# A change to a kernel

A Trainium2 kernel in raw Bass. Each change is traced through the code before it is run; then its result is given, and at the end why.

## The inputs

From the reference program:

~~~python
D_MODEL = 1024
BATCH = 1
SEQ = 1024
DEPTH = 1
PLE_DIM = 256
GRID_W = 64
H_DIFF = 4
DH_DIFF = 64
DV_DIFF = 2 * DH_DIFF
H_NA = 8
DH_NA = 64
WIN_R = 8
WIN_C = 16
N_BUCKETS = 32
MAX_DIST = 128
Q_BLOCK = 128
W_A = H_DIFF * DV_DIFF
W_B = H_NA * DH_NA
D_MIX = W_A + W_B
SPLITS = (
    2 * H_DIFF * DH_DIFF,
    2 * H_DIFF * DH_DIFF,
    W_A,
    W_A,
    W_B,
    W_B,
    W_B,
    W_B,
)
D_IN = sum(SPLITS)
EPS = 1e-6
NEG = -1e30
_first_inputs = first_inputs
_narrow_inputs = first_inputs
DEPTH_2 = 2
SSM_GROUP = 16
N_GROUPS = D_MODEL // SSM_GROUP
SSM_STATE = 64
DT_MIN = 1e-3
DT_MAX = 1e-1
N_HEADS = 8
QK_NOPE = 128
QK_ROPE = 64
V_HEAD = 128
Q_LORA = 384
KV_LORA = 256
ROPE_THETA = 10000.0
SM_SCALE = (QK_NOPE + QK_ROPE) ** -0.5
NEG_INF = -1e30
D_FF = 4 * D_MODEL
N_A_LAYERS = DEPTH_2 // 2
N_B_LAYERS = DEPTH_2 - N_A_LAYERS
DN_ALPHA = (2 * DEPTH_2) ** 0.25
DN_BETA = (8 * DEPTH_2) ** -0.25
LN_EPS = 1e-5
RMS_EPS = 1e-6
_drawn_inputs = setup_inputs
def setup_inputs(seed=0):
    out = dict(first_inputs(seed))
    for name, value in second_inputs(seed + 1).items():
        if name != "x":
            out[name + "_2"] = value
    return out
def setup_inputs(seed=0):
    import zlib
    import numpy as np
    out = dict(_drawn_inputs(seed))
    spreads = {}
    factors = {'ssm_lam_re_2': 8.0,
     'ssm_lam_im_2': 2.829,
     'ssm_log_dt_2': 2.872,
     'ssm_b_re_2': 3.937,
     'ssm_b_im_2': 3.941,
     'ssm_c_re_2': 4.003,
     'ssm_c_im_2': 3.935,
     'kv_norm_g_2': 8.0,
     'q_norm_g_2': 8.0}
    for name, (base, spread) in spreads.items():
        noise = np.random.default_rng([zlib.crc32(name.encode()), seed]).standard_normal(out[name].shape)
        drawn = base * np.exp(spread * noise) if base else spread * noise
        out[name] = __import__('jax').numpy.asarray(drawn.astype(out[name].dtype))
    for name, factor in factors.items():
        out[name] = (out[name] * factor).astype(out[name].dtype)
    return out
~~~

## The kernel

This version passes the check below. Parts that the changes do not touch are left out, as marked.

~~~python
from contextlib import ExitStack
import numpy as np
import concourse.bass as bass
from concourse import mybir
F32 = mybir.dt.float32
F32R = mybir.dt.float32r
I32 = mybir.dt.int32
ALU = mybir.AluOpType
ACT = mybir.ActivationFunctionType
AX_X = mybir.AxisListType.X
P = 128
SEQ = 1024
D = 1024
NT = SEQ // P
KT = D // P
HALF = 512
# ... lines 17 to 21 left out
H_DIFF, DH = 4, 64
# ... lines 23 to 26 left out
N_GROUPS, GCH, NST = 64, 16, 64
# ... lines 28 to 30 left out
N_HEADS, NOPE, ROPE, VH = 8, 128, 64, 128
Q_LORA, KV_LORA = 384, 256
SM_SCALE = float((NOPE + ROPE) ** -0.5)
D_FF = 4096
FB = 256
# ... lines 36 to 46 left out
        self.hi, self.lo = hi, lo
    def at(self, *idx):
        return Pair(self.hi[idx], self.lo[idx])
def f32(ap):
    return ap.bitcast(F32)
def mm3(nc, out, a, b, start, stop):
    nc.tensor.matmul(out, a.hi, b.hi, start=start, stop=False)
    nc.tensor.matmul(out, a.hi, b.lo, start=False, stop=False)
    return nc.tensor.matmul(out, a.lo, b.hi, start=False, stop=stop)
# ... lines 56 to 58 left out
        self.ps = ctx.enter_context(nc.psum_tensor("banks", [P, 8, HALF], F32))
# ... lines 60 to 70 left out
def sems(nc, ctx, prefix, names):
    made = [nc.alloc_semaphore(name=f"{prefix}_{n}") for n in names.split()]
    USED.extend(made)
    return made
# ... lines 75 to 116 left out
class RowNorm:
    def __init__(self, nc, chip, tag, gain, shift, x, dst=None, banks=(4, 5, 6, 7)):
        self.nc, self.chip, self.x, self.dst, self.banks = nc, chip, x, dst, banks
        self.params = gain, shift
        self.gtile = chip.at("gain", 196, [P, D])
        self.btile = chip.at("shift", 200, [P, D])
# ... lines 123 to 125 left out
        (self.landed, self.half, self.aggr, self.var, self.cen, self.root, self.scaled, self.done, self.turned,
         self.hi, self.lo, self.again, self.stored) = sems(
            nc, None, tag, "landed half aggr var cen root scaled done turned hi lo again stored")
    def load(self, sp):
        for dst, src in zip((self.gtile, self.btile), self.params):
            sp.dma_start(dst[:, :], row_bcast(src)).then_inc(self.landed, 16)
    def centre(self, dve, j, src=None):
        v, x = self.nc.vector, self.x
        src = x[:, j, :] if src is None else src
        if j == 0:
            dve.wait_ge(self.landed, 32)
# ... lines 137 to 144 left out
        v.scalar_tensor_tensor(x[:, j, :], src, self.mv[:, j, 0:1], self.gtile[:, :],
                               ALU.subtract, ALU.mult).then_inc(self.cen, 1)
    def take_root(self, pool, j):
        pool.wait_ge(self.var, j + 1)
        self.nc.gpsimd.tensor_tensor(self.rstd[:, j:j + 1], self.rstd[:, j:j + 1], self.chip.neghalf[:, :],
                                     ALU.pow).then_inc(self.root, 1)
    def shift(self, pool, j):
        pool.wait_ge(self.scaled, j + 1)
        self.nc.gpsimd.tensor_tensor(self.x[:, j, :], self.x[:, j, :], self.btile[:, :], ALU.add).then_inc(self.done, 1)
    def finish(self, dve, j):
        dve.wait_ge(self.root, j + 1)
# ... lines 156 to 158 left out
    def root_and_shift(self, pool, j):
        self.take_root(pool, j)
        self.shift(pool, j)
    def scale(self, act, j):
        act.wait_ge(self.root, j + 1)
        act.wait_ge(self.cen, j + 1)
        self.nc.scalar.activation(self.x[:, j, :], self.x[:, j, :], ACT.Copy,
                                  scale=self.rstd[:, j:j + 1]).then_inc(self.scaled, 1)
# ... lines 167 to 170 left out
    def turn(self, pe, j):
        pe.wait_ge(self.done, j + 1)
        if j >= 2:
            pe.wait_ge(self.lo, 2 * j - 2)
        for q in range(2):
            for k in range(4):
                last = self.nc.tensor.transpose(self.bank(j, q)[:, k * P:(k + 1) * P],
                                                self.x[:, j, (4 * q + k) * P:(4 * q + k + 1) * P], self.chip.ident[:, :])
            last.then_inc(self.turned, 1)
    def high_parts(self, act, j):
        for q in range(2):
            act.wait_ge(self.turned, 2 * j + q + 1)
            self.nc.scalar.activation(self.view(self.dst.hi, j, q), self.bank(j, q).rearrange("p (k c) -> p k c", k=4),
                                      ACT.Copy).then_inc(self.hi, 1)
    def rescale(self, act, j):
        act.wait_ge(self.turned, 2 * j + 2)
        self.nc.scalar.mul(self.x[:, j, :], self.x[:, j, :], ALPHA).then_inc(self.again, 1)
    def low_parts(self, dve, j):
        for q in range(2):
            dve.wait_ge(self.hi, 2 * j + q + 1)
            self.nc.vector.tensor_tensor(self.view(self.dst.lo, j, q), self.bank(j, q).rearrange("p (k c) -> p k c", k=4),
                                         f32(self.view(self.dst.hi, j, q)), ALU.subtract).then_inc(self.lo, 1)
def token_rows(t, h, j):
    return t[:, bass.ds(h, 1), :].rearrange("p a (r c) -> p (a c) r", r=NT)[:, j * (P // NT):(j + 1) * (P // NT), :]
class Stream:
    def __init__(self, nc, chip, ctx, tag, kb, kt, cols, sources, per=1):
        self.nc, self.kt, self.cols, self.sources, self.per = nc, kt, cols, sources, per
        size = 4 * kt * cols / KB
        raw, *bufs = kb if isinstance(kb, tuple) else (kb, kb + size, kb + 3 * size)
        self.raw = chip.at(tag + "_raw", raw, [P, kt, cols])
        self.bufs = [chip.pair(f"{tag}_buf{b}", at, [P, kt, cols]) for b, at in enumerate(bufs)]
        self.landed, self.hi, self.split, self.held = sems(nc, ctx, tag, "landed hi split held")
        self.begun = False
    def load(self, eng, n, first=False):
        if not first:
            eng.wait_ge(self.split, n)
        for dst, src in self.sources(self.raw, n):
            eng.dma_start(dst, src).then_inc(self.landed, 16)
# ... lines 209 to 213 left out
    def first_hi(self, act):
        act.wait_ge(self.landed, 16 * self.per)
        self.nc.scalar.activation(self.bufs[0].hi[:, :, :], self.raw[:, :, :], ACT.Copy).then_inc(self.hi, 1)
    def first_lo(self, dve):
        dve.wait_ge(self.hi, 1)
        self.nc.vector.tensor_tensor(self.bufs[0].lo[:, :, :], self.raw[:, :, :], f32(self.bufs[0].hi[:, :, :]),
                                     ALU.subtract).then_inc(self.split, 1)
    def do_split(self, pool, n, b, done=None):
        nc, buf = self.nc, self.bufs[b]
        pool.wait_ge(self.landed, (n + 1) * (16 * self.per))
        if done:
            pool.wait_ge(done[0], done[1])
# ... lines 226 to 233 stand in the diff
            with pool.Fori(0, chunks // 2 - 1) as i:
                for b in range(2):
                    self.do_split(pool, i * 2 + (2 + b), b, (done, i * (2 * units) + (1 + b) * units))
class InPlaceStream:
    def __init__(self, nc, chip, tag, kbs, kt, cols, sources, per):
        self.nc, self.sources, self.per = nc, sources, per
        size = 4 * kt * cols / KB
        self.bufs = [chip.pair(f"{tag}_buf{b}", kb, [P, kt, cols]) for b, kb in enumerate(kbs)]
        self.raws = [chip.at(f"{tag}_raw{b}", kb + size, [P, kt, cols]) for b, kb in enumerate(kbs)]
        self.landed, self.hi, self.split = sems(nc, None, tag, "landed hi split")
        self.begun = False
    def load(self, eng, n, first=False):
        if not first:
            eng.wait_ge(self.landed, 16 * self.per * n)
        for dst, src in self.sources(self.raws[n % 2], n):
            eng.dma_start(dst, src).then_inc(self.landed, 16)
    def first_hi(self, act):
        act.wait_ge(self.landed, 16 * self.per)
        self.nc.scalar.activation(self.bufs[0].hi[:, :, :], self.raws[0][:, :, :], ACT.Copy).then_inc(self.hi, 1)
    def first_lo(self, dve):
        dve.wait_ge(self.hi, 1)
        self.nc.vector.tensor_tensor(self.bufs[0].lo[:, :, :], self.raws[0][:, :, :], f32(self.bufs[0].hi[:, :, :]),
                                     ALU.subtract).then_inc(self.split, 1)
    def do_split(self, pool, n):
        nc, buf, raw = self.nc, self.bufs[n % 2], self.raws[n % 2]
        pool.wait_ge(self.landed, (n + 1) * (16 * self.per))
        nc.gpsimd.tensor_copy(buf.hi[:, :, :], raw[:, :, :]).then_inc(self.hi, 1)
        pool.wait_ge(self.hi, n + 1)
        nc.gpsimd.tensor_tensor(buf.lo[:, :, :], raw[:, :, :], f32(buf.hi[:, :, :]), ALU.subtract).then_inc(self.split, 1)
class Mixers:
    def __init__(self, nc, chip, io):
        self.nc, self.chip, self.io = nc, chip, io
# ... lines 266 to 269 left out
        self.raw = at("winraw", 96, [P, KT, CH])
# ... lines 271 to 316 left out
def stage_mixers(nc, chip, io, ws, x1, x_rows):
# ... lines 318 to 327 left out
    with ExitStack() as ctx:
        s_xin = sems(nc, ctx, "mxx", " ".join(str(j) for j in range(NT)))
        s_win = sems(nc, ctx, "mxw", "0 1 2 3")
        s_sst = sems(nc, ctx, "mxst", "0 1 2 3")
        (s_load, s_const, s_ident, s_pad, s_rpb, s_wide, s_bst, s_gl, s_gs, s_xg, s_v, s_e, s_cm, s_bv, s_sed, s_lam) = sems(
            nc, ctx, "mxc", "load const ident pad rpb wide bst gl gs xg v e cm bv sed lam")
        (s_xs, s_xe, s_xp, s_xn, s_xt, s_xh, s_xl) = sems(nc, ctx, "mxn", "xs xe xp xn xt xh xl")
        (s_whi, s_split, s_p, s_pe, s_sq, s_red, s_rp, s_qn, s_qt, s_qh, s_ql) = sems(
# ... lines 336 to 434 left out
        def _(pool):
            def split(piece):
# ... lines 437 to 456 left out
            def root(g):
                d, rs = dense_before(g), m.rs[:, g % 2, :]
                pool.wait_ge(s_var, 2 * d + 2)
                nc.gpsimd.tensor_tensor(rs[:, 0:1], rs[:, 0:1], chip.neghalf[:, :], ALU.pow).then_inc(s_root, 1)
                pool.wait_ge(s_root, 3 * d + 1)
                nc.gpsimd.tensor_tensor(rs[:, 0:1], rs[:, 0:1], rs[:, 1:2], ALU.mult).then_inc(s_root, 1)
                pool.wait_ge(s_root, 3 * d + 2)
                nc.gpsimd.tensor_tensor(rs[:, 0:1], rs[:, 0:1], m.r[:, g % 2, 0:1], ALU.mult).then_inc(s_root, 1)
# ... lines 465 to 699 left out
        def _(act):
# ... lines 701 to 712 left out
            def taken(n):
# ... lines 714 to 726 left out
                nc.scalar.activation(m.sq[:, a % 2, :, 0:DH], src.rearrange("p (h d) -> p h d", d=DH), ACT.Square,
                                     scale=DH ** -0.5).then_inc(s_sq, 1)
# ... lines 729 to 755 left out
            def squares(g):
                if kind_of(g) == "D":
                    act.wait_ge(s_o, g + 1)
                    nc.scalar.activation(m.at[:, g % 2, 0:P], chip.ps[:, 7, 0:P], ACT.Square, scale=m.r[:, g % 2, 0:1],
                                         accum_out=m.ss[:, g % 2, :]).then_inc(s_ss, 1)
# ... lines 761 to 1037 left out
        self.nc, self.chip, self.ws, self.rows, self.x, self.x_scale, self.norm = nc, chip, ws, rows, x, x_scale, norm
# ... lines 1039 to 1053 left out
        ps, norm = self.chip.ps, self.norm
# ... lines 1055 to 1121 left out
        self.landed, = sems(chip.nc, None, "t5", "landed")
# ... lines 1123 to 1134 left out
def stage_mixer_product(nc, chip, io, ws, yt, x, xt, pt, t, then):
# ... lines 1136 to 1139 left out
    with ExitStack() as ctx:
        s_mm, s_ev, s_tr, s_v, s_e, s_ap, s_bb, s_cc, s_p, s_pn, s_ph, s_pl, s_t, s_hi, s_lo = sems(
# ... lines 1142 to 1178 left out
        def _(pe):
# ... lines 1180 to 1195 left out
            def turn(j):
                if j >= 2:
                    pe.wait_ge(s_lo, 2 * j - 2)
                pe.wait_ge(s_ev, narrow + j + 1)
                for h in range(2):
                    for k in range(4):
                        last = nc.tensor.transpose(bank(j, h)[:, k * P:(k + 1) * P],
                                                   x[:, j, (4 * h + k) * P:(4 * h + k + 1) * P], chip.ident[:, :])
                    last.then_inc(s_t, 1)
# ... lines 1205 to 1278 left out
        def _(dve):
            tiles, lows, embedded, ticks = [0], [0], [0], [0]
# ... lines 1281 to 1289 left out
            def low_parts():
                j = lows[0]
                lows[0] += 1
                for h in range(2):
                    dve.wait_ge(s_hi, 2 * j + h + 1)
                    nc.vector.tensor_tensor(columns(xt.lo, j, h), bank(j, h).rearrange("p (k c) -> p k c", k=4),
                                            f32(columns(xt.hi, j, h)), ALU.subtract).then_inc(s_lo, 1)
# ... lines 1297 to 1302 left out
            def turn():
                if tiles[0] > narrow + lows[0] + 1 or (tiles[0] == narrow + NT and lows[0] < NT):
                    low_parts()
                elif embedded[0] < 4 and tiles[0] == (12, 13, 15, 16)[embedded[0]]:
                    embedding_low()
                elif tiles[0] < narrow + NT:
                    add()
# ... lines 1310 to 1468 left out
def stage_s5(nc, chip, io, t, x, y):
    NB, PB, GB = 8, 4, 8
    n1 = CL + 1
    with ExitStack() as ctx:
# ... lines 1473 to 1486 left out
        kt = chip.at("kt", 138.5, [GCH, GB, P])
# ... lines 1488 to 1620 left out
        def _(act):
# ... lines 1622 to 1641 left out
            def in_columns(b):
                if b >= 2:
                    act.wait_ge(s_kt, b - 1)
                for c in range(2):
                    nc.scalar.activation(bbs[b % 2][c][:, :, :], pairs(t.bb[c], b), ACT.Copy,
                                         scale=(1.0, -1.0)[c]).then_inc(s_bb, 1)
# ... lines 1648 to 1683 left out
        def _(dve):
            def turned(b):
                dve.wait_ge(s_s, b + 1)
                r0, r1 = (pairs(z, b) for z in t.rot)
                S = [chip.ps[:, 6 + c, :].rearrange("p (a n) -> p a n", a=PB) for c in range(2)]
                w = [z[:, :, :] for z in tmp]
                nc.vector.tensor_tensor(w[0], S[0], r0, ALU.mult).then_inc(s_sr, 1)
                nc.vector.tensor_tensor(w[1], S[1], r1, ALU.mult).then_inc(s_sr, 1)
                dve.wait_ge(s_sr, 6 * b + 2)
                nc.vector.tensor_tensor(g[0][:, :, :], w[0], w[1], ALU.subtract).then_inc(s_sr, 1)
                dve.wait_ge(s_sr, 6 * b + 3)
                nc.vector.tensor_tensor(w[0], S[1], r0, ALU.mult).then_inc(s_sr, 1)
                nc.vector.tensor_tensor(w[1], S[0], r1, ALU.mult).then_inc(s_sr, 1)
                dve.wait_ge(s_sr, 6 * b + 5)
                nc.vector.tensor_tensor(g[1][:, :, :], w[0], w[1], ALU.add).then_inc(s_sr, 1)
# ... lines 1699 to 1748 left out
def stage_glu(nc, chip, io, ws, yt, gt, then):
    with ExitStack() as ctx:
# ... lines 1751 to 1755 left out
        def _(sp):
            ws.load_all(sp, KT)
            sp.wait_ge(ws.split, KT)
# ... lines 1759 to 1764 left out
        def _(pe):
            pe.sem_inc(s_pr, 4)
            with pe.Fori(0, KT // 2) as i:
                for b in range(2):
                    pe.wait_ge(ws.split, i * 2 + (b + 1))
# ... lines 1770 to 1779 left out
        def _(act):
            act.sem_inc(s_lo, 2)
            with act.Fori(0, KT // 2) as i:
                for u in range(4):
# ... lines 1784 to 1788 left out
                    nc.scalar.activation(hi.rearrange("p a n -> p (a n)"), pr[:, u % 2, :], ACT.Copy).then_inc(s_hi, 1)
        @block.vector
        def _(dve):
            with dve.Fori(0, KT // 2) as i:
                for u in range(4):
# ... lines 1794 to 1799 left out
                    nc.vector.tensor_tensor(lo, pr[:, u % 2, :], f32(hi), ALU.subtract).then_inc(s_lo, 1)
def stage_mlp(nc, chip, tag, product, w1, w2, xt, x, at1, at2, norm, store=None, latent=None, heads=None):
# ... lines 1802 to 1804 left out
    NB = D_FF // FB
    M = FB // P
    with ExitStack() as ctx:
# ... lines 1808 to 1811 left out
        s_m1, s_relu, s_sq, s_ahi, s_alo, s_m2, s_acc = sems(nc, ctx, tag, "m1 relu sq ahi alo m2 acc")
# ... lines 1813 to 1815 left out
        U1, U2 = 2 * M, 2 * NT
        @block.sync
        def _(sp):
# ... lines 1819 to 1822 left out
            sp.wait_ge(product.ws.split, product.CHUNKS)
# ... lines 1824 to 1830 left out
            if latent is not None:
                sp.wait_ge(s_m1, U1 * (NB - 1))
                latent.load(sp, 0)
                sp.wait_ge(ws2.split, NB)
                sp.wait_ge(s_m2, U2 * NB)
                latent.load(sp, 1)
                sp.wait_ge(s_m2, U2 * (NB + 1))
                heads.load(sp, 0)
            if store is not None:
# ... lines 1840 to 1844 left out
        def _(pool):
            product.pool(pool)
            ws1.do_split(pool, 0, 0)
            for j in range(NT):
                first.root_and_shift(pool, j)
            ws2.do_split(pool, 0, 0, (product.mm, product.narrow + NT))
            ws1.do_split(pool, 1, 1)
            ws2.do_split(pool, 1, 1)
            with pool.Fori(0, NB // 2 - 1) as i:
                for b in range(2):
                    ws1.do_split(pool, i * 2 + (2 + b), b, (s_m1, i * (2 * U1) + (1 + b) * U1))
                    ws2.do_split(pool, i * 2 + (2 + b), b, (s_m2, i * (2 * U2) + (2 + b) * U2))
            if latent is None:
                for j in range(NT - 1):
                    norm.root_and_shift(pool, j)
# ... lines 1860 to 1869 stand in the diff
                    latent.root(pool, j, m)
                if j + 3 < NT:
                    norm.shift(pool, j + 3)
                if j == 4:
                    heads.do_split(pool, 0)
        @block.tensor
        def _(pe):
# ... lines 1877 to 1879 left out
            pe.sem_inc(s_m2, U2)
            def hidden_unit(n, b, u):
                h, m = u // M, u % M
                pe.wait_ge(s_sq, n * U1 + (u + 1))
                for k in range(KT):
                    last = mm3(nc, chip.ps[:, u, :], ws1.bufs[b].at(slice(None), k, slice(m * P, m * P + P)),
                               xt.at(slice(None), k, slice(h * HALF, h * HALF + HALF)), k == 0, k == KT - 1)
                last.then_inc(s_m1, 1)
            def hidden_half(n, b, h):
                if h == 0:
                    pe.wait_ge(ws1.split, n + 1)
                for m in range(M):
                    hidden_unit(n, b, h * M + m)
            def output_unit(n, b, w, bank, begun=False):
                t, c = w // 2, w % 2
                for m in range(M):
                    last = mm3(nc, chip.ps[:, bank, :], a.at(slice(None), m, slice(t * P, t * P + P)),
                               ws2.bufs[b].at(slice(None), m, slice(c * HALF, c * HALF + HALF)),
                               m == 0 and not begun, m == M - 1)
# ... lines 1899 to 1903 left out
            def output_half(n, b, h, at):
                if h == 0:
                    pe.wait_ge(ws2.split, n + 1)
                pe.wait_ge(s_alo, n * U1 + (M * (h + 1) + 2))
# ... lines 1908 to 1910 left out
            def outputs_of(j):
                for c in range(2):
                    pe.wait_ge(s_acc, U2 * (NB - 1) + 2 * j + c + 3)
                    output_unit(NB - 1, 1, 2 * j + c, 6 + c)
            pe.wait_ge(ws1.split, 1)
            pe.wait_ge(product.added, product.narrow + NT - 2)
            pe.wait_ge(first.lo, NT)
            hidden_unit(0, 0, 0)
            first.turn(pe, NT - 2)
            hidden_unit(0, 0, 1)
            first.turn(pe, NT - 1)
            pe.wait_ge(product.added, product.narrow + NT)
            pe.wait_ge(first.lo, 2 * NT)
            hidden_unit(0, 0, 2)
            hidden_unit(0, 0, 3)
            with pe.Fori(0, NB // 2 - 1) as i:
                for b in range(2):
                    for h in range(2):
                        output_half(i * 2 + b, b, h, (i * 2 + b) * U2 + h * NT)
                        hidden_half(i * 2 + (b + 1), 1 - b, h)
            output_half(NB - 2, 0, 0, U2 * (NB - 2))
            hidden_half(NB - 1, 1, 0)
            output_half(NB - 2, 0, 1, U2 * (NB - 2) + NT)
            output_half(NB - 1, 1, 0, U2 * (NB - 1))
            if latent is None:
                hidden_half(NB - 1, 1, 1)
                pe.wait_ge(s_acc, U2 * (NB - 1) + NT + 4)
                for t in (4, 5):
                    rows_so_far(t, 2 * t - 4)
                pe.wait_ge(s_alo, U1 * NB + 2)
                for w in range(NT, U2):
                    output_unit(NB - 1, 1, w, 4 + w % 8 if w < 12 else w - 12, w < 12)
                return
            hidden_unit(NB - 1, 1, M)
# ... lines 1945 to 1955 stand in the diff
            latent.project(pe, 4)
            norm.turn(pe, 6)
            latent.project(pe, 5)
            pe.wait_ge(s_acc, U2 * NB + 4)
            latent.turn(pe, 0)
            latent.turn(pe, 1)
            norm.turn(pe, 7)
            latent.project(pe, 6)
            latent.turn(pe, 2)
            latent.turn(pe, 3)
            latent.project(pe, 7)
            pe.wait_ge(norm.lo, 2 * NT)
            for j in range(4, NT):
                latent.turn(pe, j)
        def hidden(t, u):
            h, m = u // M, u % M
            return t[:, m, h * HALF:(h + 1) * HALF]
        @block.scalar
        def _(act):
            if latent is not None:
# ... lines 1976 to 1978 left out
            def hidden_unit(n, u, freed):
                act.wait_ge(s_m1, n * U1 + (u + 1))
                act.wait_ge(s_alo, n * U1 + (u + 1))
                nc.scalar.activation(r[:, u % 2, :], chip.ps[:, u, :], ACT.Relu).then_inc(s_relu, 1)
                act.wait_ge(s_sq, n * U1 + (u + 5))
                act.wait_ge(s_m2, freed)
                nc.scalar.activation(hidden(a.hi, u), r[:, u % 2, :], ACT.Copy).then_inc(s_ahi, 1)
            with act.Fori(0, NB - 1) as n:
                for u in range(U1):
# ... lines 1988 to 1995 stand in the diff
                hidden_unit(NB - 1, M + 1, U2 * NB)
                for j in range(3, NT - 1):
                    norm.scale(act, j)
                return
            def turned(j):
# ... lines 2001 to 2010 stand in the diff
                latent.scale(act, j, 0)
                latent.squares(act, j, 1)
                latent.scale(act, j, 1)
                if j == 5:
                    latent.high(act, 0)
                    latent.high(act, 1)
                if j + 2 < NT:
                    turned(j + 2)
# ... lines 2019 to 2024 left out
        def _(dve):
            if latent is not None:
# ... lines 2027 to 2030 left out
            def hidden_unit(n, u):
                dve.wait_ge(s_relu, n * U1 + (u + 1))
                nc.vector.tensor_tensor(r[:, u % 2, :], r[:, u % 2, :], chip.ps[:, u, :], ALU.mult).then_inc(s_sq, 1)
                dve.wait_ge(s_ahi, n * U1 + (u + 1))
                nc.vector.tensor_tensor(hidden(a.lo, u), r[:, u % 2, :], f32(hidden(a.hi, u)),
                                        ALU.subtract).then_inc(s_alo, 1)
            def hidden_half(n, h):
                for m in range(M):
                    hidden_unit(n, h * M + m)
            def add(t, c, bank, at):
                dve.wait_ge(s_m2, at + (U2 + 1))
# ... lines 2042 to 2057 left out
            add_half(0, U2 * (NB - 2), {})
            hidden_half(NB - 1, 0)
            dve.wait_ge(s_acc, U2 * (NB - 2) + NT + 4)
            add_half(1, U2 * (NB - 2) + NT, {})
            add_half(0, U2 * (NB - 1), {1: 0, 3: 1})
            if latent is None:
                hidden_unit(NB - 1, M)
                norm.centre(dve, 2)
                hidden_unit(NB - 1, M + 1)
                norm.centre(dve, 3)
                for j in (4, 5):
                    dve.wait_ge(s_m2, U2 * NB + 2 * j + 2)
                    norm.centre(dve, j, chip.ps[:, 2 * j - 4:2 * j - 2, :].rearrange("p a n -> p (a n)"))
                for j in (6, 7):
                    for c in range(2):
                        add(j, c, 2 * (j - 6) + c, U2 * (NB - 1) + 2 * j + c)
                    dve.wait_ge(s_acc, U2 * (NB - 1) + NT + 4 + 2 * (j - 5))
# ... lines 2075 to 2077 left out
            def summed(j):
                for c in range(2):
                    add(j, c, 6 + c, U2 * (NB - 1) + 2 * j + c)
                dve.wait_ge(s_acc, U2 * (NB - 1) + 2 * j + 6)
                norm.centre(dve, j)
            norm.centre(dve, 2)
            hidden_unit(NB - 1, M)
# ... lines 2085 to 2097 stand in the diff
                if j + 2 < NT:
                    norm.low_parts(dve, j + 2)
                if j == 6:
                    latent.low(dve, 2)
                    latent.low(dve, 3)
            for j in range(4, NT):
                latent.low(dve, j)
class Latents:
    WIDTH = (KV_LORA, Q_LORA)
    BANK = (6, 7, 6, 7, 4, 5, 6, 7)
    def __init__(self, nc, chip, io, rows):
        at = chip.at
        self.nc, self.chip, self.io, self.rows = nc, chip, io, rows
        self.w = [chip.pair("kvp", 96, [P, KT, KV_LORA + ROPE]), chip.pair("qp", 136, [P, KT, Q_LORA])]
        self.raw = [at("kvraw", 106, [P, KT, KV_LORA + ROPE]), at("qraw", 148, [P, KT, Q_LORA])]
# ... lines 2113 to 2115 left out
        self.kropet = chip.pair("kropet", 196, [P, 1, SEQ])
        self.ang, self.red, self.rq = (at(f"ang{n}", 120 + n, [P, NT, ROPE // 2]) for n in range(3))
        self.post, self.posf = at("pos", 123, [P, NT], I32), at("posf", 123.25, [P, NT])
        self.freq = at("freq", 123.5, [P, ROPE // 2])
        self.cos, self.sin = at("cos", 204, [P, NT, ROPE // 2]), at("sin", 205, [P, NT, ROPE // 2])
        self.var = at("latvar", 206.75, [P, NT, 2])
# ... lines 2122 to 2129 stand in the diff
        name = ("kv_w_a_2", "q_w_a_2")[m]
        sp.dma_start(self.raw[m][:, :, :], self.io[name].rearrange("(k p) n -> p k n", p=P)).then_inc(self.landed[m], 16)
    def load_small(self, sp):
        io = self.io
        sp.dma_start(self.post[:, :], io["positions_2"].rearrange("(p j) -> p j", j=NT)).then_inc(self.landed[2], 16)
        sp.dma_start(self.freq[:, :], row_bcast(io["c_freq"])).then_inc(self.landed[2], 16)
        sp.dma_start(self.gains[:, 0:2], io["kv_norm_g_2"].rearrange("(k p) -> p k", p=P),
                     allow_slow_non_contiguous=True).then_inc(self.landed[2], 16)
        sp.dma_start(self.gains[:, 2:5], io["q_norm_g_2"].rearrange("(k p) -> p k", p=P),
# ... lines 2139 to 2146 stand in the diff
    def angles(self, dve):
        v, ticks = self.nc.vector, [0]
        def link(ins):
            ticks[0] += 1
            ins.then_inc(self.angled, 1)
            dve.wait_ge(self.angled, ticks[0])
        ang, red, rq = (z[:, :, :] for z in (self.ang, self.red, self.rq))
        half = [P, NT, ROPE // 2]
        dve.wait_ge(self.landed[2], 64)
# ... lines 2156 to 2164 left out
    def waves(self, act):
        act.wait_ge(self.angled, 8)
        self.nc.scalar.activation(self.sin[:, :, :], self.red[:, :, :], ACT.Sin).then_inc(self.waved, 1)
        self.nc.scalar.activation(self.cos[:, :, :], self.red[:, :, :], ACT.Sin, scale=0.5).then_inc(self.waved, 1)
    def cosines(self, dve):
        v, cos = self.nc.vector, self.cos[:, :, :]
        dve.wait_ge(self.waved, 2)
        v.tensor_tensor(cos, cos, cos, ALU.mult).then_inc(self.angled, 1)
        dve.wait_ge(self.angled, 9)
        v.tensor_scalar(cos, cos, -2.0, 1.0, ALU.mult, ALU.add).then_inc(self.angled, 1)
        dve.wait_ge(self.angled, 10)
    def project(self, pe, j):
        for m in range(2):
            width = (KV_LORA + ROPE, Q_LORA)[m]
            if j:
                pe.wait_ge(self.scaled[m], j)
                if m == 0:
                    pe.wait_ge(self.rt_done, 4 * j)
            else:
                pe.wait_ge(self.split, (m + 1) * (KT // 2))
# ... lines 2185 to 2188 left out
    def squares(self, act, j, m):
        w = self.WIDTH[m]
        act.wait_ge(self.made[m], j + 1)
        self.nc.scalar.activation(self.c[m][:, j, :], self.chip.ps[:, 2 + m, 0:w], ACT.Square,
                                  accum_out=self.var[:, j, m:m + 1]).then_inc(self.squared[m], 1)
# ... lines 2194 to 2197 left out
    def root(self, pool, j, m):
        pool.wait_ge(self.even[m], j + 1)
        v = self.var[:, j, m:m + 1]
        self.nc.gpsimd.tensor_tensor(v, v, self.chip.neghalf[:, :], ALU.pow).then_inc(self.rooted[m], 1)
    def scale(self, act, j, m):
        act.wait_ge(self.rooted[m], j + 1)
        self.nc.scalar.activation(self.c[m][:, j, :], self.chip.ps[:, 2 + m, 0:self.WIDTH[m]], ACT.Copy,
                                  scale=self.var[:, j, m:m + 1]).then_inc(self.scaled[m], 1)
    def rope(self, dve, j):
        v = self.nc.vector
        dve.wait_ge(self.scaled[0], j + 1)
        if j:
            dve.wait_ge(self.roped, 2 * j)
        x1, x2 = (self.chip.ps[:, 2, KV_LORA + 32 * h:KV_LORA + 32 * h + 32] for h in range(2))
        cos, sin = self.cos[:, j, :], self.sin[:, j, :]
        for n, (a, by) in enumerate(((x1, cos), (x2, sin), (x1, sin), (x2, cos))):
            v.tensor_tensor(self.rt[n][:, :], a, by, ALU.mult).then_inc(self.rt_done, 1)
        dve.wait_ge(self.rt_done, 4 * j + 4)
        v.tensor_tensor(self.krope[:, j, 0:32], self.rt[0][:, :], self.rt[1][:, :], ALU.subtract).then_inc(self.roped, 1)
        v.tensor_tensor(self.krope[:, j, 32:64], self.rt[2][:, :], self.rt[3][:, :], ALU.add).then_inc(self.roped, 1)
    def parts(self, t, j):
        return t.rearrange("p k (c j) -> p k c j", j=NT)[:, :, :, j]
    def turn(self, pe, j):
        pe.wait_ge(self.scaled[1], j + 1)
        pe.wait_ge(self.roped, 2 * j + 2)
        if j in (2, 3, 6, 7):
            pe.wait_ge(self.lows, 4 * (j - 1 if j < 6 else j - 3))
        bank = self.chip.ps[:, self.BANK[j], :]
        for k in range(Q_LORA // P):
            self.nc.tensor.transpose(bank[:, k * P:(k + 1) * P], self.c[1][:, j, k * P:(k + 1) * P], self.chip.ident[:, :])
        for h in range(2):
            last = self.nc.tensor.matmul(bank[ROPE * h:ROPE * h + ROPE, 3 * P:4 * P], self.krope[:, j, :],
                                         self.chip.ident[:, :], start=True, stop=True)
        last.then_inc(self.turned, 1)
    def high(self, act, j):
        act.wait_ge(self.turned, j + 1)
        bank = self.chip.ps[:, self.BANK[j], :]
        for k in range(Q_LORA // P):
            self.nc.scalar.activation(self.parts(self.cqt.hi[:, k:k + 1, :], j)[:, 0, :], bank[:, k * P:(k + 1) * P],
                                      ACT.Copy, scale=self.gains[:, 2 + k:3 + k]).then_inc(self.highs, 1)
        self.nc.scalar.activation(self.parts(self.kropet.hi, j)[:, 0, :], bank[:, 3 * P:4 * P],
                                  ACT.Copy).then_inc(self.highs, 1)
    def low(self, dve, j):
        bank, v = self.chip.ps[:, self.BANK[j], :], self.nc.vector
        dve.wait_ge(self.highs, 4 * j + 4)
        for k in range(Q_LORA // P):
            hi, lo = (self.parts(t[:, k:k + 1, :], j)[:, 0, :] for t in (self.cqt.hi, self.cqt.lo))
            v.scalar_tensor_tensor(lo, bank[:, k * P:(k + 1) * P], self.gains[:, 2 + k:3 + k], f32(hi),
                                   ALU.mult, ALU.subtract).then_inc(self.lows, 1)
        hi, lo = (self.parts(t, j)[:, 0, :] for t in (self.kropet.hi, self.kropet.lo))
        v.tensor_tensor(lo, bank[:, 3 * P:4 * P], f32(hi), ALU.subtract).then_inc(self.lows, 1)
class HeadWeights:
    def __init__(self, nc, chip, io):
# ... lines 2251 to 2253 left out
        kv, q = [P, KV_LORA // P, NOPE], [P, Q_LORA // P, NOPE + P]
        self.w = [chip.pair("kwp", 160, kv), chip.pair("qwp", 164, q)]
        self.raw = [chip.at("kw", 161, kv), chip.at("qw", 167, q)]
        self.landed, self.hi, self.split = sems(nc, None, "hw", "landed hi split")
# ... lines 2258 to 2264 left out
    def do_split(self, pool, h):
        pool.wait_ge(self.landed, h * 64 + 64)
        for n in range(2):
            self.nc.gpsimd.tensor_copy(self.w[n].hi[:, :, :], self.raw[n][:, :, :]).then_inc(self.hi, 1)
            pool.wait_ge(self.hi, h * 2 + n + 1)
            self.nc.gpsimd.tensor_tensor(self.w[n].lo[:, :, :], self.raw[n][:, :, :], f32(self.w[n].hi[:, :, :]),
                                         ALU.subtract).then_inc(self.split, 1)
class ValueWeights:
# ... lines 2273 to 2276 left out
        self.w, self.raw = chip.pair("vwp", kb, shape), chip.at("vw", kb + 2, shape)
        self.landed, self.hi, self.split = sems(nc, None, "vw", "landed hi split")
# ... lines 2279 to 2282 left out
    def do_split(self, pool, p):
        pool.wait_ge(self.landed, p * 32 + 32)
        self.nc.gpsimd.tensor_copy(self.w.hi[:, :, :, :], self.raw[:, :, :, :]).then_inc(self.hi, 1)
        pool.wait_ge(self.hi, p + 1)
        self.nc.gpsimd.tensor_tensor(self.w.lo[:, :, :, :], self.raw[:, :, :, :], f32(self.w.hi[:, :, :, :]),
                                     ALU.subtract).then_inc(self.split, 1)
    def at(self, k):
        return Pair(*(t[:, k, :, :].rearrange("p a n -> p (a n)") for t in (self.w.hi, self.w.lo)))
def stage_attention(nc, chip, io, latent, heads, ot, then):
    KQ, KV = Q_LORA // P, KV_LORA // P
    cqt, kropet, wp = latent.cqt, latent.kropet, heads.w
    with ExitStack() as ctx:
# ... lines 2295 to 2300 left out
        kt = chip.pair("kt", 16, [P, SEQ])
# ... lines 2302 to 2304 left out
        turn = [chip.at("turn_a", 194, [P, HALF]), chip.at("turn_b", 204, [P, HALF])]
# ... lines 2306 to 2330 left out
        VALUE_BANK = (6, 7, 1, 3)
        def pair_of_tiles(n):
            return v[:, 2 * n:2 * n + 2, :, :].rearrange("p t a n -> p (t a n)")
        @block.sync
        def _(sp):
            values.load(sp, 0)
            for h in range(1, N_HEADS):
                sp.wait_ge(s_nope, 2 * h)
                heads.load(sp, h)
                if h % 2:
                    sp.wait_ge(s_v, h + 1)
# ... lines 2342 to 2358 left out
        def _(pe):
# ... lines 2360 to 2376 left out
            def keys(h, half):
                pe.wait_ge(heads.split, 2 * h + 1)
                last = project(half, lambda k: wp[0].at(slice(None), k, slice(None)), ckvt, KV, half)
                last.then_inc(s_k, 1)
            def rope(h, half):
                pe.wait_ge(heads.split, 2 * h + 2)
# ... lines 2383 to 2390 left out
            def value_tiles(p, half):
                pe.wait_ge(values.split, p + 1)
# ... lines 2393 to 2396 left out
                last.then_inc(s_v, 1)
            def scores(h, t):
                w = (t + 1) * P
                for c0 in range(0, w, HALF):
# ... lines 2401 to 2403 left out
                    mm3(nc, out, qt.at(slice(None), slice(t * P, t * P + P)), kt.at(slice(None), slice(c0, c0 + n)), True, False)
# ... lines 2405 to 2419 left out
            for h in range(N_HEADS):
# ... lines 2421 to 2425 left out
                folded(h, 0)
                nope(h, 1)
                if h % 2 == 0:
                    pe.wait_ge(s_ol, h * NT + NT)
                    value_tiles(h // 2, 0)
                pe.wait_ge(s_kl, 2 * h + 2)
# ... lines 2432 to 2441 stand in the diff
                    for n in range(t + 1):
                        last = nc.tensor.transpose(chip.ps[:, 4 + n // 4, (n % 4) * P:(n % 4 + 1) * P],
# ... lines 2444 to 2451 stand in the diff
                        keys(h + 1, t + 2 - NT)
                    if t:
                        turn_rows(h, t - 1)
                    if t < 2:
                        pe.wait_ge(s_vd, 4 * (h // 2) + 2)
                    pe.wait_ge(s_ol, h * NT + (t + 7))
# ... lines 2458 to 2466 left out
        def _(act):
            for n in range(4):
                act.wait_ge(s_first, n + 1)
                nc.scalar.activation(by_token(ckvt.hi[:, n // 2, :], n % 2), banked(n), ACT.Copy,
                                     scale=latent.gains[:, n // 2:n // 2 + 1]).then_inc(s_chi, 1)
            for n in range(2):
                act.wait_ge(s_first, n + 5)
                for half in range(2):
                    nc.scalar.activation(by_token(turn[half][:, :], n), banked(4 + n)[:, :, half * 64:half * 64 + 64],
                                         ACT.Copy).then_inc(s_turn, 1)
            act.wait_ge(s_mask, 2)
            nc.scalar.activation(mask_r[:, :], mask[:, :], ACT.Copy).then_inc(s_round, 1)
            nc.scalar.activation(ident_r[:, :], chip.ident[:, :], ACT.Copy).then_inc(s_round, 1)
            def key_high(h):
                for half in range(2):
                    act.wait_ge(s_k, 2 * h + half + 1)
                    nc.scalar.activation(kt.hi[:, cols(half)], chip.ps[:, half, :], ACT.Copy).then_inc(s_kh, 1)
            def nope_high(h, half):
                act.wait_ge(s_nope, 2 * h + half + 1)
                nc.scalar.activation(qt.hi[:, cols(half)], chip.ps[:, 2 + half, :], ACT.Copy, scale=SM_SCALE).then_inc(s_qh, 1)
            def rope_high(h, half):
                act.wait_ge(s_fd, 2 * h + half + 1)
                nc.scalar.activation(qrt[:, cols(half)], chip.ps[:, 4 + half, :], ACT.Copy, scale=SM_SCALE).then_inc(s_rh, 1)
# ... lines 2490 to 2493 left out
            def high_part(h, t):
                act.wait_ge(s_ot, h * NT + t + 1)
                nc.scalar.activation(token_rows(ot.hi, h, t), turned_rows(t), ACT.Copy).then_inc(s_oh, 1)
            key_high(0)
            for h in range(N_HEADS):
# ... lines 2499 to 2504 left out
                for t in range(NT):
                    w = min(t + 1, 4) * P
                    act.wait_ge(s_t, h * NT + t + 1)
                    nc.scalar.activation(pt[:, t % 2, 0:w], chip.ps[:, 4, 0:w], ACT.Copy).then_inc(s_ta, 1)
# ... lines 2509 to 2516 left out
        def _(dve):
            for m, (wave, by) in enumerate(((latent.cos, 1.0), (latent.cos, 1.0), (latent.sin, -1.0), (latent.sin, 1.0))):
                nc.vector.tensor_scalar(rotor[:, :, m, :], wave[:, :, :], by, None, ALU.mult).then_inc(s_rotor, 1)
            for n in range(4):
                dve.wait_ge(s_chi, n + 1)
                hi, lo = (by_token(t[:, n // 2, :], n % 2) for t in (ckvt.hi, ckvt.lo))
                nc.vector.scalar_tensor_tensor(lo, banked(n), latent.gains[:, n // 2:n // 2 + 1], f32(hi),
                                               ALU.mult, ALU.subtract).then_inc(s_clo, 1)
# ... lines 2525 to 2528 left out
            def key_low(h):
                for half in range(2):
                    dve.wait_ge(s_kh, 2 * h + half + 1)
                    nc.vector.tensor_tensor(kt.lo[:, cols(half)], chip.ps[:, half, :], f32(kt.hi[:, cols(half)]),
                                            ALU.subtract).then_inc(s_kl, 1)
            def rope_parts(h, half):
                dve.wait_ge(s_rope, 2 * h + half + 1)
                nc.vector.tensor_tensor(parts[:, cols(half)], chip.ps[:, 4 + half, :], turn[half][:, :], ALU.mult).then_inc(s_parts, 1)
            def nope_low(h, half):
                dve.wait_ge(s_qh, 2 * h + half + 1)
                nc.vector.scalar_tensor_tensor(qt.lo[:, cols(half)], chip.ps[:, 2 + half, :], SM_SCALE,
                                               f32(qt.hi[:, cols(half)]), ALU.mult, ALU.subtract).then_inc(s_ql, 1)
            def rope_low(h, half):
# ... lines 2542 to 2551 stand in the diff
                dve.wait_ge(s_mx, h * NT + t + 1)
                nc.vector.tensor_scalar(mx[:, t % 2:t % 2 + 1], mx[:, t % 2:t % 2 + 1], -1.0, None, ALU.mult).then_inc(s_nm, 1)
            def scaled_rows(h, t):
                dve.wait_ge(s_inv, h * NT + t + 1)
                dve.wait_ge(s_o, h * NT + t + 1)
                nc.vector.tensor_scalar(rows[:, t % 2, :], chip.ps[:, 6 + t % 2, 0:P], inv[:, t % 2:t % 2 + 1], None,
                                        ALU.mult).then_inc(s_rows, 1)
            def low_part(h, t):
                dve.wait_ge(s_oh, h * NT + t + 1)
                hi, lo = (token_rows(o, h, t) for o in (ot.hi, ot.lo))
                nc.vector.tensor_tensor(lo, turned_rows(t), f32(hi), ALU.subtract).then_inc(s_ol, 1)
            key_low(0)
            for h in range(N_HEADS):
                rope_parts(h, 0)
                if h:
                    low_part(h - 1, NT - 1)
                rope_parts(h, 1)
                nope_low(h, 0)
# ... lines 2570 to 2581 stand in the diff
                    dve.wait_ge(s_ex, h * NT + t + 1)
                    nc.vector.reciprocal(inv[:, t % 2:t % 2 + 1], z[:, t % 2:t % 2 + 1]).then_inc(s_inv, 1)
                    if t >= 4:
                        dve.wait_ge(s_t, h * NT + t + 1)
# ... lines 2586 to 2591 stand in the diff
                if h + 1 < N_HEADS:
                    key_low(h + 1)
            low_part(N_HEADS - 1, NT - 1)
def build(nc, io):
    with ExitStack() as ctx:
        chip = Chip(nc, ctx)
# ... lines 2598 to 2620 left out
        after = chip.pair("h2t", 0, [P, KT, SEQ])
        latent, heads = Latents(nc, chip, io, after), HeadWeights(nc, chip, io)
# ... lines 2623 to 2682 left out
~~~

## The check

Each version is built for the chip and then run in the instruction-level simulator with its race detector on. The run must end, and the outputs must be finite and agree with the reference within bounds. A version can fail by a data race, a semaphore race, a deadlock, NaN or inf, wrong values, a read of memory that it has not written, or a refusal by the build. The simulator fills memory that was never written with NaN and refuses most reads of bytes that still belong to an earlier tile.

## Change 1, to the kernel above

~~~diff
--- before.py
+++ after.py
@@ -226,8 +226,11 @@
             pool.sem_inc(self.held, 1)
         nc.gpsimd.tensor_copy(buf.hi[:, :, :], self.raw[:, :, :]).then_inc(self.hi, 1)
         pool.wait_ge(self.hi, n + 1)
-        nc.gpsimd.tensor_tensor(buf.lo[:, :, :], self.raw[:, :, :], f32(buf.hi[:, :, :]),
-                                ALU.subtract).then_inc(self.split, 1)
+        per = max(1, self.kt // 4)
+        for k in range(0, self.kt, per):
+            hi, lo, raw = (t[:, k:k + per, :] for t in (buf.hi, buf.lo, self.raw))
+            ins = nc.gpsimd.tensor_tensor(lo, raw, f32(hi), ALU.subtract)
+        ins.then_inc(self.split, 1)
     def split_all(self, pool, chunks, done, units):
         self.do_split(pool, 1, 1)
         if chunks > 2:
@@ -1860,10 +1863,16 @@
                 norm.take_root(pool, NT - 1)
                 return
             latent.do_split(pool, 0)
-            for j in range(3):
-                norm.root_and_shift(pool, j)
-            latent.do_split(pool, 1)
-            for j in range(NT):
+            norm.root_and_shift(pool, 0)
+            latent.low_parts(pool, 1)
+            norm.root_and_shift(pool, 1)
+            norm.take_root(pool, 2)
+            latent.root(pool, 0, 0)
+            norm.shift(pool, 2)
+            norm.take_root(pool, 3)
+            latent.root(pool, 0, 1)
+            norm.shift(pool, 3)
+            for j in range(1, NT):
                 if j + 3 < NT:
                     norm.take_root(pool, j + 3)
                 for m in range(2):
@@ -1945,11 +1954,11 @@
             norm.turn(pe, 0)
             hidden_unit(NB - 1, 1, M + 1)
             pe.wait_ge(s_acc, U2 * (NB - 1) + NT + 4)
-            norm.turn(pe, 1)
             pe.wait_ge(s_sq, U1 * NB + 4)
             for j in range(4):
                 latent.project(pe, j)
                 if j == 0:
+                    norm.turn(pe, 1)
                     pe.wait_ge(s_alo, U1 * NB + 2)
                 outputs_of(j + 4)
                 norm.turn(pe, j + 2)
@@ -1988,8 +1997,11 @@
                     hidden_unit(n, u, n * U2 + NT * (u // M + 1))
             for u in range(M):
                 hidden_unit(NB - 1, u, U2 * (NB - 1) + NT)
-            for j in range(2):
-                norm.scale(act, j)
+            if latent is not None:
+                latent.high_parts(act, 1)
+            norm.scale(act, 0)
+            if latent is None:
+                norm.scale(act, 1)
             hidden_unit(NB - 1, M, U2 * NB)
             if latent is None:
                 norm.scale(act, 2)
@@ -2001,10 +2013,17 @@
                 norm.high_parts(act, j)
                 norm.rescale(act, j)
             turned(0)
+            hidden_unit(NB - 1, M + 1, U2 * NB)
+            norm.scale(act, 1)
+            latent.squares(act, 0, 0)
             norm.scale(act, 2)
-            hidden_unit(NB - 1, M + 1, U2 * NB)
+            latent.scale(act, 0, 0)
+            latent.squares(act, 0, 1)
+            norm.scale(act, 3)
+            latent.scale(act, 0, 1)
             turned(1)
-            for j in range(NT):
+            turned(2)
+            for j in range(1, NT):
                 latent.squares(act, j, 0)
                 if j + 3 < NT:
                     norm.scale(act, j + 3)
@@ -2085,13 +2104,14 @@
             norm.low_parts(dve, 0)
             hidden_unit(NB - 1, M + 1)
             norm.centre(dve, 3)
-            norm.low_parts(dve, 1)
             for j in range(NT):
                 if 4 <= j + 3 < NT:
                     summed(j + 3)
                 latent.mean(dve, j, 0)
                 latent.mean(dve, j, 1)
                 latent.rope(dve, j)
+                if j == 0:
+                    norm.low_parts(dve, 1)
                 if j == 5:
                     latent.low(dve, 0)
                     latent.low(dve, 1)
@@ -2122,8 +2142,9 @@
         self.gains = at("latgains", 206.875, [P, 5])
         self.rt = [at(f"krt{n}", 207.1875 + n / 8, [P, ROPE // 2]) for n in range(4)]
         self.landed = sems(nc, None, "latld", "kv q small")
-        (self.whi, self.split, self.angled, self.waved, self.turned, self.highs, self.lows, self.roped,
-         self.rt_done) = sems(nc, None, "lat", "whi split angled waved turned highs lows roped rt")
+        (self.split, self.angled, self.waved, self.turned, self.highs, self.lows, self.roped,
+         self.rt_done) = sems(nc, None, "lat", "split angled waved turned highs lows roped rt")
+        self.whi = sems(nc, None, "latwhi", "kv q")
         self.made, self.squared, self.even, self.rooted, self.scaled = (
             sems(nc, None, f"lat{name}", "kv q") for name in ("made", "squared", "even", "rooted", "scaled"))
     def load(self, sp, m):
@@ -2139,8 +2160,13 @@
                      allow_slow_non_contiguous=True).then_inc(self.landed[2], 16)
     def do_split(self, pool, m):
         pool.wait_ge(self.landed[m], 16)
-        self.nc.gpsimd.tensor_copy(self.w[m].hi[:, :, :], self.raw[m][:, :, :]).then_inc(self.whi, 1)
-        pool.wait_ge(self.whi, m + 1)
+        self.nc.gpsimd.tensor_copy(self.w[m].hi[:, :, :], self.raw[m][:, :, :]).then_inc(self.whi[m], 1)
+        self.low_parts(pool, m)
+    def high_parts(self, act, m):
+        act.wait_ge(self.landed[m], 16)
+        self.nc.scalar.activation(self.w[m].hi[:, :, :], self.raw[m][:, :, :], ACT.Copy).then_inc(self.whi[m], 1)
+    def low_parts(self, pool, m):
+        pool.wait_ge(self.whi[m], 1)
         for k in range(0, KT, 2):
             hi, lo, raw = (t[:, k:k + 2, :] for t in (self.w[m].hi, self.w[m].lo, self.raw[m]))
             self.nc.gpsimd.tensor_tensor(lo, raw, f32(hi), ALU.subtract).then_inc(self.split, 1)
@@ -2432,10 +2458,10 @@
                 pe.wait_ge(s_ql, 2 * h + 1)
                 pe.wait_ge(s_rl, 2 * h + 1)
                 scores(h, 0)
-                pe.wait_ge(s_ql, 2 * h + 2)
                 scores(h, 1)
                 folded(h, 1)
                 if h % 2 == 0:
+                    pe.wait_ge(s_ql, 2 * h + 2)
                     value_tiles(h // 2, 1)
                 for t in range(NT):
                     pe.wait_ge(s_ex, h * NT + t + 1)
@@ -2444,8 +2470,10 @@
                                                    s[:, t % 2, n * P:(n + 1) * P], chip.ident[:, :])
                     last.then_inc(s_t, 1)
                     if t + 2 == 4:
+                        pe.wait_ge(s_ql, 2 * h + 2)
                         pe.wait_ge(s_rl, 2 * h + 2)
-                        pe.wait_ge(s_vd, 4 * (h // 2) + 4)
+                    if t + 2 in (4, 5):
+                        pe.wait_ge(s_vd, 4 * (h // 2) + t + 1)
                     if t + 2 < NT:
                         scores(h, t + 2)
                     elif h + 1 < N_HEADS:
@@ -2542,10 +2570,9 @@
                 dve.wait_ge(s_rh, 2 * h + half + 1)
                 nc.vector.scalar_tensor_tensor(qrt[ROPE:P, cols(half)], chip.ps[ROPE:P, 4 + half, :], SM_SCALE,
                                                f32(qrt[ROPE:P, cols(half)]), ALU.mult, ALU.subtract).then_inc(s_rl, 1)
-            def value_copies(p, half):
-                dve.wait_ge(s_v, 2 * p + half + 1)
-                for n in range(2 * half, 2 * half + 2):
-                    nc.vector.tensor_copy(pair_of_tiles(n), chip.ps[:, VALUE_BANK[n], :]).then_inc(s_vd, 1)
+            def value_copy(p, n):
+                dve.wait_ge(s_v, 2 * p + n // 2 + 1)
+                nc.vector.tensor_copy(pair_of_tiles(n), chip.ps[:, VALUE_BANK[n], :]).then_inc(s_vd, 1)
             def maximum(h, t):
                 dve.wait_ge(s_sc, h * NT + t + 1)
                 nc.vector.reduce_max(mx[:, t % 2:t % 2 + 1], wide(t), axis=mybir.AxisListType.X).then_inc(s_mx, 1)
@@ -2570,12 +2597,10 @@
                 rope_low(h, 0)
                 nope_low(h, 1)
                 if h % 2 == 0:
-                    value_copies(h // 2, 0)
+                    value_copy(h // 2, 0)
+                    value_copy(h // 2, 1)
                 maximum(h, 0)
                 maximum(h, 1)
-                rope_low(h, 1)
-                if h % 2 == 0:
-                    value_copies(h // 2, 1)
                 for t in range(NT):
                     if t:
                         scaled_rows(h, t - 1)
@@ -2586,6 +2611,10 @@
                         nc.vector.tensor_copy(pt[:, t % 2, HALF:(t + 1) * P], chip.ps[:, 5, 0:(t - 3) * P]).then_inc(s_td, 1)
                     if t + 2 < NT:
                         maximum(h, t + 2)
+                    if t == 0:
+                        rope_low(h, 1)
+                    if t < 2 and h % 2 == 0:
+                        value_copy(h // 2, 2 + t)
                     if t:
                         low_part(h, t - 1)
                 scaled_rows(h, NT - 1)
~~~

### Trace

1. Hunks, in order.
 - `Stream.do_split`: one subtract on `buf.lo` becomes several over slices of `per` rows; only the last increments `split`.
 - Pool tail of `stage_mlp`: `low_parts(pool, 1)` follows `root_and_shift(0)`; latent roots of tile 0 are interleaved with norm shifts 1, 2, 3.
 - PE: `norm.turn(pe, 1)` moves behind `latent.project(pe, 0)`.
 - Act: `latent.high_parts(act, 1)` added; norm scales 0 to 3, squares and scales of latent tile 0, `turned(1)` and `turned(2)` reordered.
 - DVE: `norm.low_parts(dve, 1)` moves from before the loop to behind `latent.rope(dve, 0)`.
 - `Latents`: `whi` becomes two semaphores; `do_split` is cut into copy and `low_parts`.
 - Attention PE: the `s_ql` wait moves later; the `s_vd` wait splits over t=2 and t=3.
 - Attention DVE: `value_copies` becomes `value_copy`; `rope_low(h, 1)` and copies 2, 3 move into the t loop.

2. Does the sliced subtract cover the buffer? With kt=8, per=2 and k=0,2,4,6; with kt=2 (ws2), per=1 and k=0,1. All rows are covered and the hi operand is complete through `pool.wait_ge(self.hi, n + 1)`. Each Q7 core keeps its own partitions and takes its instructions in turn (the Trainium skill's GPSIMD page), so the last slice's completion on all cores follows the earlier ones. `split` still rises by one per chunk.

3. Is Act's early write of the q weights safe? `qp` hi is 136 to 148 KiB, lo is 148 to 160, and `qraw` at 148 is the lo half. Act waits `self.landed[m], 16`, and that DMA is issued only after `sp.wait_ge(ws2.split, NB)` and `sp.wait_ge(s_m2, U2 * NB)`. Earlier users of 136 to 160 named by those waits are finished. The placement of ws2 is left out, but the old copy relied on the same landing semaphore. Pool reads raw and hi after `whi[1] >= 1`, which follows the landing. The copy is SBUF to SBUF on ScalarE, legal.

4. Can the new order deadlock? Pool: split(0), root and shift 0, low_parts(1) on Act's `whi[1]`. Act reaches `high_parts` after hidden units 0 and 1 of block NB-1, and its landing hangs on output block NB-2, whose `s_alo` counts are earlier. PE: turn(0), hidden unit 3, then project(0) on `split` 8. `split` 8 precedes shift(1) on Pool, so turn(1) behind project(0) is not circular. Act: `scale(1)`, then `squares(0,0)` on `made[0]`, then `scale(2)` on root 3, which Pool issues after shift(1). `latent.scale(0,0)` needs Pool's root, which needs DVE's `mean`, reached after centre(3). `latent.root(0,1)` needs `squares(0,1)`, which Act issues after `latent.scale(0,0)`; Pool's shift(2) only needs `scale(2)`. `turned(1)` needs turn(1); `turned(2)` needs turn(2), which waits for `lo >= 2` and `done >= 3`, both earlier. No cycle appears.

5. What ordered `project(1)` with the transposed tile 1 before? The tail interleaves norm turns with projections, and `Latents` receives `after` (the `h2t` pair) as `rows`. The body of `project` at 2185 to 2188 is left out, as is the norm's `dst` in `build`. The printed waits are `scaled[m] >= j` and, for m=0, `rt_done >= 4 * j`. Tile j is complete only after `norm.high_parts` on Act and `norm.low_parts` on DVE. For j=0 the cover is `pe.wait_ge(s_sq, U1 * NB + 4)`: DVE issues `low_parts(0)` before `hidden_unit(NB - 1, M + 1)`, whose `s_sq` is that count. For j=2, `rt_done >= 8` comes from rope(1), which follows `low_parts(2)` at the end of DVE's trip 0. For j=7, `rt_done >= 28` comes from rope(6), after `low_parts(7)` in trip 5. So the waits fit the reading that project j consumes norm tile j, with DVE order as the carrier.

6. Does that cover still hold for j=1? Before, DVE ran `low_parts(1)`, then the loop with rope(0), so `rt_done >= 4` implied `norm.lo` = 4. Now DVE runs mean(0,0), mean(0,1), rope(0), giving `rt_done` = 4, and only then `low_parts(1)`. The waits on PE after project(0), up to project(1) with m=0:
 - turn(1): `done >= 2`, no `lo` wait as j<2.
 - `s_alo` at `U1 * NB + 2`: an older DVE instruction.
 - outputs_of(4): `s_acc` at `U2 * (NB - 1) + 11` and 12, the second equal to the `NT + 4` count already met.
 - turn(2): `done >= 3`, `lo >= 2`, which is tile 0 alone.
 - project(1), m=0: `scaled[0] >= 1`, `rt_done >= 4`.
 None follows `low_parts(1)`.

7. Is the high half ordered instead? Act's sequence is `latent.scale(act, 0, 0)` (scaled[0]=1), `squares(0,1)`, `norm.scale(3)`, `latent.scale(0,1)`, then `turned(1)`, whose `high_parts(1)` writes tile 1's hi. project(1) with m=0 may start once `scaled[0]` is 1 and rope(0) has multiplied; rope(0) itself needs only `scaled[0]`. So PE may read tile 1 hi while Act is still waiting for the Pool root of (0,1). For m=1, `scaled[1] >= 1` also precedes `turned(1)`. Both halves are unordered with the PE reads, and the stale read is even the likely schedule. Could the left-out four lines hold the wait? `Latents` holds no norm object, only `rows`, so no printed name gives it `norm.lo`.

8. Do later tiles recover? project(2) waits for `rt_done >= 8`; rope(1) follows low_parts(1) and low_parts(2) on DVE. Only tile 1 is exposed.

9. Attention: scores(h,1) writes columns 0 to 255 and reads query columns 128 to 255, half 0, covered by `s_ql` 2h+1. The `s_ql` 2h+2 wait stands before `value_tiles(.., 1)`, which fills banks 1 and 3, and before scores(h,4).

10. `rope_low(h,1)` reads bank 5; transposes reach bank 5 only at n=4, t=4, after the `s_rl` 2h+2 wait at t=2. `s_vd` +3 at t=2 covers copy 2 (bank 1) and +4 at t=3 covers copy 3 (bank 3). DVE issues copies 2 and 3 in trips 0 and 1, before PE needs them. The exact score banks are left out; nothing here contradicts them.

11. Weighing: the splits, the `whi` pair and the attention moves close on printed waits. The moved `norm.low_parts(dve, 1)` took away the only order between tile 1's writes and project(1). The forecast is a data race on the `h2t` tile, between PE's reads and the Act and DVE writes; stale values could follow, but the race is the first thing met. The residual doubt is the left-out body of `project`.

Verdict before the run: it fails with a data race (chance of passing: 10 in 100).

### Result

The version failed with a data race.

~~~text
RaceCondition: Single-core race (core 0)
WRITE(h2t_hi_178_15215) without proper synchronization with prior op READ(h2t_hi_178_15215) which is PE instruction #12461, but this WRITE is only synchronized with PE instructions through #12435.
Prior Instruction I-17436 :  PE Matmult out=[dt.float32@banks_set+1024:[[4096, 128], [1, 320]]] in=[dt.float32r@kvp_lo_181_15218_set:[[2560, 128], [1, 320]], dt.float32r@h2t_hi_178_15215_set+128:[[8192, 128], [1, 128]]] start_tensor_calc=False stop_tensor_calc=False tile_size=(128, 128) tile_position=(0, 0) 
Current Instruction I-18130 : ACT Activation wait:S[n7_turned]>=3 out=[dt.float32r@h2t_hi_178_15215_set+128:[[8192, 128], [1024, 4], [1, 128]]] in=[dt.float32@banks_set+2048:[[4096, 128], [1, 512]], 0, 1, 0] func=ActivationFunctionType.Copy  update:S[n7_hi]++1
~~~

## Trying a fix

Steps 6 and 7 found this fault. The read is project(1) on kvp_lo and h2t_hi columns from +128, into bank 2; the write is high_parts(1), q=0, waiting n7_turned>=3. The repair makes PE wait for norm.lo 4 before project(1), covering both halves.

~~~diff
--- before.py
+++ after.py
@@ -1957,4 +1957,6 @@
             pe.wait_ge(s_sq, U1 * NB + 4)
             for j in range(4):
+                if j == 1:
+                    pe.wait_ge(norm.lo, 4)
                 latent.project(pe, j)
                 if j == 0:
~~~

The fourth norm.lo increment follows both hi writes and both lo writes of tile 1, and PE has already issued turn(1). Act and DVE need only project(0), the Pool roots and turn(1) to get there, so no cycle arises. Tiles 2 to 7 stay covered by rt_done. The remaining risk is a second fault in the attention moves, whose score banks are left out. Chance of passing: 87 in 100.

The patched version passed the check.

The pass confirms that nothing but the missing order on tile 1 failed this check; it was not run on a chip. The patch cures the fault: project(1) reads tile 1 and now waits for all of its writes. It gives up any overlap of project(1) with the writes of tile 1. By the printed code, `norm.low_parts(dve, 1)` between `latent.mean(dve, 0, 1)` and `latent.rope(dve, 0)` would serve too, at the price of part of the change; this was not run.

## Why change 1 failed

The rule comes from the code's waits and the skill pages: engines run independently and only semaphores order them. In the passing kernel Act ran `turned(1)` ahead of `latent.scale(act, 0, 0)`, so the count of `scaled[0]` implied the high half. DVE ran `norm.low_parts(dve, 1)` ahead of `latent.rope(dve, 0)`, so that of `rt_done` implied the low half. The change moved each behind the instruction whose count had implied it, and put no wait in its place. A chip would be harmed too, because project(1) can multiply old bytes (not run).

The trace in hindsight. Steps 6 and 7 decided it, and the reported pair is step 7's.

Step 11 is false in "took away the only order": in the passing kernel the high half had a second order, because Act ran `turned(1)` before `latent.scale(act, 0, 0)`, so `scaled[0]` 1 covered it. The low half had a second order as well: `scaled[0]` 1 waits on Pool's root of tile 0, and that root on DVE's `latent.mean(dve, 0, 0)`, which stood behind `norm.low_parts(dve, 1)`.

Steps 5 to 7 rested on the left-out body of `project`. The message settles that project(1) reads tile 1 and that no hidden wait ordered the high half. It does not name the low half, whose missing order is read from the printed DVE code; the patch covers both halves with one wait, so its pass does not tell them apart.

To carry over. When work is moved behind other work on an engine, list each consumer on another engine that relied on that order through the semaphore of a different instruction, and check that its count, or another wait, still implies the moved reads and writes.
